# Column passes of the output and down projections retiled to two-row-block by 512-column weight tiles, with per-bank evacuation; matmul order in the feature-major up projection

A Trainium2 kernel in Tile, reviewed for correctness before it was run.

## The reference

~~~python
import math
import jax, jax.numpy as jnp
from jax import lax
import numpy as np
D_MODEL = 2048
BATCH = 1
SEQ = 256
DEPTH = 2
N_HEADS = 32
N_KV_HEADS = 4
HEAD_DIM = D_MODEL // N_HEADS
GROUP = N_HEADS // N_KV_HEADS
Q_DIM = N_HEADS * HEAD_DIM
KV_DIM = N_KV_HEADS * HEAD_DIM
D_FF = 4 * D_MODEL
WINDOW = 128
MOBA_BLOCK = 256
MOBA_TOPK = 3
MOBA_Q_CHUNK = 16
N_A_LAYERS = (DEPTH + 1) // 2
N_B_LAYERS = DEPTH - N_A_LAYERS
RMS_EPS = 1e-6
NEG_INF = -1e30
kernel_name = "yoco_swa_sink_moba_hybrid"
def rmsnorm(x, g):
    xf = x.astype(jnp.float32)
    y = xf * lax.rsqrt(jnp.mean(xf * xf, axis=-1, keepdims=True) + RMS_EPS)
    return (y * g.astype(jnp.float32)).astype(x.dtype)
def alibi_slopes(n):
    return jnp.exp2(-8.0 * jnp.arange(1, n + 1, dtype=jnp.float32) / n)
def sq_relu_mlp(x, w_up, w_down):
    h = jax.nn.relu(x @ w_up)
    return (h * h) @ w_down
def sliding_window_sink_attention(q, k, v, sinks, slopes):
    B, T, H, dh = q.shape
    nb = T // WINDOW
    qb = q.reshape(B, nb, WINDOW, N_KV_HEADS, GROUP, dh)
    kb = k.reshape(B, nb, WINDOW, N_KV_HEADS, dh)
    vb = v.reshape(B, nb, WINDOW, N_KV_HEADS, dh)
    def with_prev(a):
        prev = jnp.concatenate([jnp.zeros_like(a[:, :1]), a[:, :-1]], axis=1)
        return jnp.concatenate([prev, a], axis=2)
    kk, vv = with_prev(kb), with_prev(vb)
    s = jnp.einsum('bnqkgd,bnskd->bkgnqs', qb, kk).astype(jnp.float32) * (1.0 / math.sqrt(dh))
    qi = jnp.arange(WINDOW)[:, None] + WINDOW
    si = jnp.arange(2 * WINDOW)[None, :]
    dist = qi - si
    band = (dist >= 0) & (dist < WINDOW)
    n_idx = jnp.arange(nb)[:, None, None]
    mask = band[None] & ((n_idx > 0) | (si[None] >= WINDOW))
    bias = -slopes[:, :, None, None, None] * dist.astype(jnp.float32)[None, None, None]
    s = jnp.where(mask, s + bias, NEG_INF)
    sink = jnp.broadcast_to(sinks.astype(jnp.float32).reshape(N_KV_HEADS, GROUP, 1, 1, 1),
                            s.shape[:-1] + (1,))
    p = jax.nn.softmax(jnp.concatenate([s, sink], axis=-1), axis=-1)[..., :-1]
    o = jnp.einsum('bkgnqs,bnskd->bnqkgd', p.astype(v.dtype), vv)
    return o.reshape(B, T, H * dh)
def moba_shared_kv_side(x, kv_norm, w_kv_shared):
    B, T, _ = x.shape
    kv = rmsnorm(x, kv_norm) @ w_kv_shared
    k, v = jnp.split(kv, [KV_DIM], axis=-1)
    nblk = -(-T // MOBA_BLOCK)
    pad = nblk * MOBA_BLOCK - T
    def blocks(a):
        a = jnp.pad(a.reshape(B, T, N_KV_HEADS, HEAD_DIM), ((0, 0), (0, pad), (0, 0), (0, 0)))
        return a.reshape(B, nblk, MOBA_BLOCK, N_KV_HEADS, HEAD_DIM).transpose(0, 3, 1, 2, 4)
    kblk, vblk = blocks(k), blocks(v)
    counts = jnp.clip(T - jnp.arange(nblk) * MOBA_BLOCK, 1, MOBA_BLOCK).astype(jnp.float32)
    kmean = (kblk.astype(jnp.float32).sum(axis=3) / counts[:, None]).astype(k.dtype)
    return kblk, vblk, kmean
def moba_attention(q, kblk, vblk, kmean, slopes):
    B, T, H, dh = q.shape
    nblk = kblk.shape[2]
    ks = min(MOBA_TOPK, nblk)
    scale = 1.0 / math.sqrt(dh)
    q5 = q.reshape(B, T, N_KV_HEADS, GROUP, dh)
    gate = jnp.einsum('btkgd,bknd->bkgtn', q5, kmean).astype(jnp.float32)
    qblock = jnp.arange(T) // MOBA_BLOCK
    past = jnp.arange(nblk)[None, :] < qblock[:, None]
    gate = jnp.where(past, gate, NEG_INF)
    _, idx = lax.top_k(gate, ks)
    valid = idx < qblock[:, None]
    nc = T // MOBA_Q_CHUNK
    q_c = q5.reshape(B, nc, MOBA_Q_CHUNK, N_KV_HEADS, GROUP, dh).transpose(1, 0, 3, 4, 2, 5)
    idx_c = jnp.moveaxis(idx.reshape(B, N_KV_HEADS, GROUP, nc, MOBA_Q_CHUNK, ks), 3, 0)
    val_c = jnp.moveaxis(valid.reshape(B, N_KV_HEADS, GROUP, nc, MOBA_Q_CHUNK, ks), 3, 0)
    t0s = jnp.arange(nc, dtype=jnp.int32) * MOBA_Q_CHUNK
    b_ix = jnp.arange(B)[:, None, None, None, None]
    kv_ix = jnp.arange(N_KV_HEADS)[None, :, None, None, None]
    slopes4 = slopes[:, :, None, None]
    slopes5 = slopes[:, :, None, None, None]
    blk_pos = jnp.arange(MOBA_BLOCK)
    def step(args):
        qc, ic, vc, t0 = args
        pos_t = t0 + jnp.arange(MOBA_Q_CHUNK)
        k_sel = kblk[b_ix, kv_ix, ic]
        v_sel = vblk[b_ix, kv_ix, ic]
        s_sel = jnp.einsum('bkgqd,bkgqjsd->bkgqjs', qc, k_sel).astype(jnp.float32) * scale
        dist_sel = (pos_t[:, None, None] - (ic[..., None] * MOBA_BLOCK + blk_pos)).astype(jnp.float32)
        s_sel = jnp.where(vc[..., None], s_sel - slopes5 * dist_sel, NEG_INF)
        s_sel = s_sel.reshape(B, N_KV_HEADS, GROUP, MOBA_Q_CHUNK, ks * MOBA_BLOCK)
        j0 = t0 // MOBA_BLOCK
        k_own = lax.dynamic_index_in_dim(kblk, j0, axis=2, keepdims=False)
        v_own = lax.dynamic_index_in_dim(vblk, j0, axis=2, keepdims=False)
        dist_own = pos_t[:, None] - (j0 * MOBA_BLOCK + blk_pos)[None, :]
        s_own = jnp.einsum('bkgqd,bksd->bkgqs', qc, k_own).astype(jnp.float32) * scale
        s_own = jnp.where(dist_own >= 0, s_own - slopes4 * dist_own.astype(jnp.float32), NEG_INF)
        p = jax.nn.softmax(jnp.concatenate([s_sel, s_own], axis=-1), axis=-1).astype(vblk.dtype)
        p_sel = p[..., :ks * MOBA_BLOCK].reshape(B, N_KV_HEADS, GROUP, MOBA_Q_CHUNK, ks, MOBA_BLOCK)
        p_own = p[..., ks * MOBA_BLOCK:]
        return (jnp.einsum('bkgqjs,bkgqjsd->bkgqd', p_sel, v_sel)
                + jnp.einsum('bkgqs,bksd->bkgqd', p_own, v_own))
    o = lax.map(step, (q_c, idx_c, val_c, t0s))
    return o.transpose(1, 0, 4, 2, 3, 5).reshape(B, T, H * dh)
def setup_inputs(seed: int = 0) -> dict:
    key = jax.random.key(seed)
    ks = jax.random.split(key, 16)
    f32 = jnp.float32
    def w(k, shape, fan_in):
        return jax.random.normal(k, shape, f32) * (fan_in ** -0.5)
    def gain(k, shape):
        return 1.0 + 0.05 * jax.random.normal(k, shape, f32)
    return {
        "x": jax.random.normal(ks[0], (BATCH, SEQ, D_MODEL), f32),
        "w_qkv_a": w(ks[1], (N_A_LAYERS, D_MODEL, Q_DIM + 2 * KV_DIM), D_MODEL),
        "sinks_a": 0.5 * jax.random.normal(ks[2], (N_A_LAYERS, N_HEADS), f32),
        "w_o_a": w(ks[3], (N_A_LAYERS, Q_DIM, D_MODEL), Q_DIM),
        "kv_norm": gain(ks[4], (D_MODEL,)),
        "w_kv_shared": w(ks[5], (D_MODEL, 2 * KV_DIM), D_MODEL),
        "w_q_b": w(ks[6], (N_B_LAYERS, D_MODEL, Q_DIM), D_MODEL),
        "w_o_b": w(ks[7], (N_B_LAYERS, Q_DIM, D_MODEL), Q_DIM),
        "norm_attn_pre": gain(ks[8], (DEPTH, D_MODEL)),
        "norm_attn_post": gain(ks[9], (DEPTH, D_MODEL)),
        "norm_mlp_pre": gain(ks[10], (DEPTH, D_MODEL)),
        "norm_mlp_post": gain(ks[11], (DEPTH, D_MODEL)),
        "w_up": w(ks[12], (DEPTH, D_MODEL, D_FF), D_MODEL),
        "w_down": w(ks[13], (DEPTH, D_FF, D_MODEL), D_FF),
    }
def reference(x, w_qkv_a, sinks_a, w_o_a, kv_norm, w_kv_shared, w_q_b, w_o_b,
              norm_attn_pre, norm_attn_post, norm_mlp_pre, norm_mlp_post, w_up, w_down):
    B, T, _ = x.shape
    slopes = alibi_slopes(N_HEADS).reshape(N_KV_HEADS, GROUP)
    shared = None
    for l in range(DEPTH):
        h = rmsnorm(x, norm_attn_pre[l])
        if l < N_A_LAYERS:
            qkv = h @ w_qkv_a[l]
            q, k, v = jnp.split(qkv, [Q_DIM, Q_DIM + KV_DIM], axis=-1)
            mix = sliding_window_sink_attention(
                q.reshape(B, T, N_HEADS, HEAD_DIM),
                k.reshape(B, T, N_KV_HEADS, HEAD_DIM),
                v.reshape(B, T, N_KV_HEADS, HEAD_DIM),
                sinks_a[l], slopes) @ w_o_a[l]
        else:
            j = l - N_A_LAYERS
            q = (h @ w_q_b[j]).reshape(B, T, N_HEADS, HEAD_DIM)
            kblk, vblk, kmean = shared
            mix = moba_attention(q, kblk, vblk, kmean, slopes) @ w_o_b[j]
        x = x + rmsnorm(mix, norm_attn_post[l])
        h = rmsnorm(x, norm_mlp_pre[l])
        x = x + rmsnorm(sq_relu_mlp(h, w_up[l], w_down[l]), norm_mlp_post[l])
        if l == N_A_LAYERS - 1:
            shared = moba_shared_kv_side(x, kv_norm, w_kv_shared)
    return x
_drawn_inputs = setup_inputs
def setup_inputs(seed=0):
    import zlib
    import numpy as np
    out = dict(_drawn_inputs(seed))
    spreads = {}
    factors = {}
    for name, (base, spread) in spreads.items():
        noise = np.random.default_rng([zlib.crc32(name.encode()), seed]).standard_normal(out[name].shape)
        drawn = base * np.exp(spread * noise) if base else spread * noise
        out[name] = __import__('jax').numpy.asarray(drawn.astype(out[name].dtype))
    for name, factor in factors.items():
        out[name] = (out[name] * factor).astype(out[name].dtype)
    return out
~~~

## The kernel before

This version passed the check below.

~~~python
from contextlib import ExitStack
import numpy as np
import concourse.bass as bass
import concourse.tile as tile
from concourse import mybir
from concourse.masks import make_identity
from concourse._compat import with_exitstack
F32 = mybir.dt.float32
F32R = mybir.dt.float32r
BF16 = mybir.dt.bfloat16
AF = mybir.ActivationFunctionType
ALU = mybir.AluOpType
AX = mybir.AxisListType
P = 128
T = 256
NH = 2
D = 2048
KT = D // P
H = 32
HKV = 4
G = H // HKV
HD = 64
KVD = HKV * HD
FF = 8192
FB = 2048
EPS = 1e-6
STAG = 5
RBUFS = 3
WBUFS = 6
SCORES = (3, 6)
TURNS = ((11, 12), (16, 18))
MIX = 3
WARM = 16
X1_AT = 2
SLOPES = [float(s) for s in np.exp2(-8.0 * np.arange(1, H + 1, dtype=np.float32) / H).astype(np.float32)]
MASKED = -1e32
@with_exitstack
def trunk(ctx: ExitStack, tc: tile.TileContext, x, w_qkv_a, sinks_a, w_o_a, kv_norm, w_kv_shared,
          w_q_b, w_o_b, n_attn_pre, n_attn_post, n_mlp_pre, n_mlp_post, w_up, w_down, out):
    nc = tc.nc
    pool = ctx.enter_context(tc.tile_pool(name="pool", bufs=1))
    psum = ctx.enter_context(tc.tile_pool(name="psum", bufs=4, space=bass.MemoryType.PSUM))
    def bank(tag, name):
        return psum.tile([P, 512], F32, tag=tag, name=name)
    nc.scalar.preload_act_table_set("natural_log_exp_and_others")
    xs = [pool.tile([P, D], F32, tag="res", bufs=2, name=f"x{hf}") for hf in range(NH)]
    def load_x(hf):
        for c in range(4):
            cs = slice(c * 512, (c + 1) * 512)
            nc.sync.dma_start(xs[hf][:, cs], x[0, hf * P:(hf + 1) * P, cs])
    load_x(0)
    ident = pool.tile([P, P], F32, name="ident")
    make_identity(nc, ident)
    warm = bank("a", "warm")
    for i in range(WARM):
        nc.tensor.transpose(warm[:, :P], ident, ident)
    eps = pool.tile([P, 1], F32, name="eps")
    nc.vector.memset(eps, EPS)
    gcol = pool.tile([P, 5 * KT], F32, name="gcol")
    def load_gains(i0, gains):
        n = len(gains) * KT
        raw = pool.tile([n, P], F32, name=f"graw{i0}")
        for i, g in enumerate(gains):
            nc.scalar.dma_start(raw[i * KT:(i + 1) * KT], g.rearrange("(k p) -> k p", p=P))
        ps = bank("b", "gps")
        nc.tensor.transpose(ps[:, :n], raw, ident[:n, :n])
        nc.vector.tensor_copy(gcol[:, i0 * KT:i0 * KT + n], ps[:, :n])
    load_gains(0, [n_attn_pre[0]])
    near = pool.tile([P, T], F32, name="near")
    full = pool.tile([P, T], F32, name="full")
    nc.gpsimd.iota(full, pattern=[[1, T]], base=-P, channel_multiplier=-1,
                   allow_small_or_imprecise_dtypes=True)
    nc.gpsimd.affine_select(out=full, in_=full, pattern=[[-1, T]], compare_op=ALU.is_ge, fill=MASKED,
                            base=P, channel_multiplier=1)
    nc.gpsimd.affine_select(out=near, in_=full, pattern=[[1, T]], compare_op=ALU.is_ge, fill=MASKED,
                            base=-1, channel_multiplier=-1)
    sink = pool.tile([P, H], F32, name="sink")
    nc.gpsimd.dma_start(sink, bass.AP(tensor=sinks_a.tensor, offset=sinks_a.offset, ap=[[0, P], [1, H]]))
    def weights(src, shape, gain=None):
        raw = pool.tile([P, *shape], F32, tag="raw", bufs=RBUFS, name="raw")
        hi = pool.tile([P, *shape], F32R, tag="hi", bufs=WBUFS, name="hi")
        lo = pool.tile([P, *shape], F32R, tag="lo", bufs=WBUFS, name="lo")
        nc.sync.dma_start(raw, src)
        if gain is None:
            nc.scalar.activation(hi, raw, AF.Copy)
            nc.vector.tensor_sub(lo, raw, hi.bitcast(F32))
        else:
            for i in range(shape[0]):
                c = gain[0] * KT + gain[1] + i
                g = gcol[:, c:c + 1]
                nc.scalar.activation(hi[:, i], raw[:, i], AF.Copy, scale=g)
                nc.vector.scalar_tensor_tensor(lo[:, i], raw[:, i], g, hi[:, i].bitcast(F32),
                                               op0=ALU.mult, op1=ALU.subtract)
        return hi, lo
    def rows(w, k0, nk, c0, nc_):
        return w[k0 * P:(k0 + nk) * P, c0:c0 + nc_].rearrange("(k p) n -> p k n", p=P)
    def rstd_of(parts):
        s = pool.tile([P, 6], F32, tag="stat", bufs=12, name="stat")
        nc.vector.reduce_sum(s[:, 0:1], parts, axis=AX.X)
        nc.scalar.activation(s[:, 1:2], s[:, 0:1], AF.Ln, bias=eps, scale=1.0 / D)
        nc.scalar.activation(s[:, 2:3], s[:, 1:2], AF.Exp, scale=-0.5)
        nc.vector.tensor_scalar(s[:, 3:4], s[:, 0:1], 1.0 / D, EPS, op0=ALU.mult, op1=ALU.add)
        nc.vector.scalar_tensor_tensor(s[:, 4:5], s[:, 2:3], s[:, 2:3], s[:, 3:4], op0=ALU.mult, op1=ALU.mult)
        nc.vector.tensor_scalar(s[:, 4:5], s[:, 4:5], -0.5, 1.5, op0=ALU.mult, op1=ALU.add)
        nc.vector.tensor_mul(s[:, 5:6], s[:, 2:3], s[:, 4:5])
        return s[:, 5:6]
    def square_sum(acc, src):
        junk = pool.tile([P, 512], BF16, tag="junk", bufs=2, name="junk")
        nc.scalar.activation(junk, src, AF.Square, accum_out=acc)
    def parts_tile():
        return pool.tile([P, 4], F32, tag="parts", bufs=8, name="parts")
    turned = [None]
    def x_rstd(hf):
        a = parts_tile()
        with tc.issue_after(turned[0]):
            for c in range(4):
                square_sum(a[:, c:c + 1], xs[hf][:, c * 512:(c + 1) * 512])
        return rstd_of(a)
    def add_normed(hf, ug, parts, each):
        r = rstd_of(parts)
        for c in range(4):
            cs = slice(c * 512, (c + 1) * 512)
            nc.vector.scalar_tensor_tensor(xs[hf][:, cs], ug[:, cs], r, xs[hf][:, cs], op0=ALU.mult, op1=ALU.add)
            each(hf, c)
    def to_T(dst, name):
        def each(hf, c):
            if not dst:
                dst.extend(act_tiles("x", name))
            pt = bank("b", f"pt{c}")
            for j in range(4):
                k = 4 * c + j
                nc.tensor.transpose(pt[:, j * P:(j + 1) * P], xs[hf][:, k * P:(k + 1) * P], ident)
            pt4 = pt.rearrange("p (j t) -> p j t", t=P)
            hi = dst[c][:, :, hf * P:(hf + 1) * P]
            turned[0] = nc.scalar.activation(hi, pt4, AF.Copy).ins
            nc.vector.tensor_sub(dst[c][:, :, T + hf * P:T + (hf + 1) * P], pt4, hi.bitcast(F32))
        return each
    def act_tiles(tag, name):
        return [pool.tile([P, 4, 2 * T], F32R, tag=tag, bufs=4, name=f"{name}{i}") for i in range(4)]
    def halves(tiles, k, hf):
        t = tiles[k // 4][:, k % 4]
        return t[:, hf * P:(hf + 1) * P], t[:, T + hf * P:T + (hf + 1) * P]
    def mm_tok(ps, xh, xl, wh, wl, first, last):
        nc.tensor.matmul(ps, xh, wh, start=first, stop=False)
        nc.tensor.matmul(ps, xh, wl, start=False, stop=False)
        nc.tensor.matmul(ps, xl, wh, start=False, stop=last)
    def head_proj(xT, w, c0, gi, second=None):
        acc = [bank("a", f"kv{hf}") for hf in range(NH)]
        def step(hf, i, hl):
            for j in range(2):
                k = 2 * i + j
                mm_tok(acc[hf], *halves(xT, k, hf), hl[0][:, j], hl[1][:, j], k == 0, k == KT - 1)
        n = KT // 2
        head = []
        for i in range(min(STAG, n)):
            head.append(weights(rows(w, 2 * i, 2, c0, 512), (2, 512), (gi, 2 * i)))
            step(0, i, head[i])
            if second and i == X1_AT:
                second()
        for i, hl in enumerate(head):
            step(1, i, hl)
        for i in range(STAG, n):
            hl = weights(rows(w, 2 * i, 2, c0, 512), (2, 512), (gi, 2 * i))
            for hf in range(NH):
                step(hf, i, hl)
        return acc
    def kv_evac(acc, r):
        ks = pool.tile([P, HKV, 2, T], F32R, tag="k", bufs=1, name="ks")
        vs = []
        pk = bank("b", "pk")
        for hf in range(NH):
            kt = pool.tile([P, KVD], F32, tag="kb", bufs=4, name="ktok")
            nc.scalar.activation(kt, acc[hf][:, :KVD], AF.Copy, scale=r[hf])
            v = pool.tile([P, HKV, 2, HD], F32R, tag="v", bufs=2, name="vs")
            src = acc[hf][:, KVD:].rearrange("p (g d) -> p g d", d=HD)
            nc.scalar.activation(v[:, :, 0, :], src, AF.Copy, scale=r[hf])
            nc.vector.scalar_tensor_tensor(v[:, :, 1, :], src, r[hf], v[:, :, 0, :].bitcast(F32),
                                           op0=ALU.mult, op1=ALU.subtract)
            vs.append(v)
            for j in range(2):
                nc.tensor.transpose(pk[:, j * T + hf * P:j * T + (hf + 1) * P], kt[:, j * P:(j + 1) * P], ident)
        for g in range(HKV):
            a = slice((g % 2) * HD, (g % 2) * HD + HD)
            b = slice(HD - (g % 2) * HD, P - (g % 2) * HD)
            src = pk[a, (g // 2) * T:(g // 2 + 1) * T]
            nc.scalar.activation(ks[a, g, 0], src, AF.Copy)
            nc.scalar.activation(ks[b, g, 0], src, AF.Copy)
            nc.vector.tensor_sub(ks[a, g, 1], src, ks[a, g, 0].bitcast(F32))
            nc.vector.tensor_sub(ks[b, g, 1], src, ks[a, g, 0].bitcast(F32))
        return ks, vs
    def q_proj(xT, w, g, gi):
        acc = [bank("a", f"q{i}") for i in range(2)]
        for i in range(KT // 2):
            hi, lo = weights(rows(w, 2 * i, 2, g * 512, 512), (2, 512), (gi, 2 * i))
            for j in range(2):
                k = 2 * i + j
                t = xT[k // 4][:, k % 4]
                for f in range(4):
                    o = acc[f // 2][:, (f % 2) * T:(f % 2 + 1) * T]
                    fs = slice(f * P, (f + 1) * P)
                    nc.tensor.matmul(o, hi[:, j, fs], t[:, :T], start=(k == 0 and f % 2 == 0), stop=False,
                                     skip_group_check=True)
                    nc.tensor.matmul(o, hi[:, j, fs], t[:, T:], start=False, stop=False, skip_group_check=True)
                    nc.tensor.matmul(o, lo[:, j, fs], t[:, :T], start=False, stop=(k == KT - 1),
                                     skip_group_check=True)
                rounds(1)
        qs = []
        for f in range(4):
            src = acc[f // 2][:, (f % 2) * T:(f % 2 + 1) * T]
            q = pool.tile([P, 2, T], F32R, tag="q", bufs=4, name=f"qs{f}")
            for e in range(2):
                a = slice(e * HD, e * HD + HD)
                b = slice(HD - e * HD, P - e * HD)
                nc.scalar.activation(q[a, e], src[a], AF.Copy, scale=0.125)
                nc.vector.scalar_tensor_tensor(q[b, e], src[a], 0.125, q[a, e].bitcast(F32),
                                               op0=ALU.mult, op1=ALU.subtract)
            qs.append(q)
        return qs
    agenda, clock = [], [0]
    def plan(after, fn):
        agenda.append((clock[0] + after, len(agenda), fn))
    def rounds(n):
        for _ in range(n):
            clock[0] += 1
            due = sorted(e for e in agenda if e[0] <= clock[0])
            for e in due:
                agenda.remove(e)
                e[2]()
    def attention(g, qs, ks, vs, oT, dist, with_sink, r, std):
        def scores(qb, hp):
            nk = P * (qb + 1)
            if hp == 0:
                pr[qb] = pool.tile([P, G, T], F32, tag="acc", bufs=2, name="pr")
                st[qb] = pool.tile([P, 5, G], F32, tag="st", bufs=4, name="st")
            ps = bank("b", "sc")
            biases = []
            for e in range(2):
                h = 2 * hp + e
                gh = g * G + h
                o = ps[:, e * T:(e + 1) * T]
                lhs = qs[hp][:, e, qb * P:(qb + 1) * P]
                bias = pool.tile([P, T], F32, tag="bias", bufs=4, name="bias")
                nc.gpsimd.tensor_scalar(bias[:, :nk], dist[:, T - nk:], std[qb], SLOPES[gh], op0=ALU.mult, op1=ALU.mult)
                nc.tensor.matmul(o, lhs, ks[:, g, 0], start=True, stop=False)
                nc.tensor.matmul(o, lhs, ks[:, g, 1], start=False, stop=True)
                biases.append(bias)
            for e, bias in enumerate(biases):
                h = 2 * hp + e
                gh = g * G + h
                o = ps[:, e * T:e * T + nk]
                nc.vector.tensor_tensor_reduce(pr[qb][:, h, :nk], o, bias[:, :nk], r[qb],
                                               sink[:, gh:gh + 1] if with_sink else MASKED,
                                               ALU.add, ALU.max, st[qb][:, 0, h:h + 1])
        def softmax(qb):
            nk = P * (qb + 1)
            mx, nmax, ssum, es, rs = (st[qb][:, i] for i in range(5))
            nc.vector.tensor_scalar(nmax, mx, -1.0, None, op0=ALU.mult)
            if with_sink:
                nc.vector.tensor_sub(es, sink[:, g * G:(g + 1) * G], mx)
                nc.scalar.activation(es, es, AF.Exp)
            for h in range(G):
                p = pr[qb][:, h, :nk]
                nc.scalar.activation(p, p, AF.Exp, bias=nmax[:, h:h + 1], accum_out=ssum[:, h:h + 1])
            if with_sink:
                nc.vector.tensor_add(ssum, ssum, es)
            nc.vector.reciprocal(rs, ssum)
            for h in range(G):
                p = pr[qb][:, h, :nk]
                if h % 4 == 0:
                    nc.scalar.activation(p, p, AF.Copy, scale=rs[:, h:h + 1])
                else:
                    nc.vector.tensor_scalar(p, p, rs[:, h:h + 1], None, op0=ALU.mult)
        def turn(qb, b, kb):
            pt = bank("b", "pT")
            for j in range(4):
                nc.tensor.transpose(pt[:, j * P:(j + 1) * P], pr[qb][:, 4 * b + j, kb * P:(kb + 1) * P], ident)
            ph = pool.tile([P, 512], F32R, tag="pT", bufs=4, name="ph")
            pl = pool.tile([P, 512], F32R, tag="pT", bufs=4, name="pl")
            nc.scalar.activation(ph, pt, AF.Copy)
            nc.vector.tensor_sub(pl, pt, ph.bitcast(F32))
            pT[qb, b, kb] = ph, pl
        def mix(qb, b):
            po = bank("b", "po")
            for kb in range(qb + 1):
                ph, pl = pT.pop((qb, b, kb))
                v = vs[kb][:, g].rearrange("p a d -> p (a d)")
                nc.tensor.matmul(po, v, ph, start=(kb == 0), stop=False)
                nc.tensor.matmul(po, v, pl, start=False, stop=(kb == qb))
            po4 = po.rearrange("p (a e t) -> p a e t", e=2, t=P)
            tmp = pool.tile([P, 2, P], F32, tag="kb", bufs=4, name="otmp")
            o = pool.tile([P, 2, P], F32, tag="kb", bufs=4, name="ofull")
            for e in range(2):
                a = slice(e * HD, e * HD + HD)
                c = slice(HD - e * HD, P - e * HD)
                nc.scalar.activation(tmp[a], po4[c, :, e], AF.Copy)
                nc.vector.tensor_add(o[a], po4[a, :, e], tmp[a])
            hi = oT[g][:, 2 * b:2 * b + 2, qb * P:(qb + 1) * P]
            lo = oT[g][:, 2 * b:2 * b + 2, T + qb * P:T + (qb + 1) * P]
            nc.scalar.activation(hi, o, AF.Copy)
            nc.gpsimd.tensor_sub(lo, o, hi.bitcast(F32))
        pr, st, pT = {}, {}, {}
        for qb in range(2):
            for hp in range(G // 2):
                plan(SCORES[qb] + hp, lambda qb=qb, hp=hp: scores(qb, hp))
            plan(SCORES[qb] + G // 2, lambda qb=qb: softmax(qb))
            for b in range(2):
                for kb in range(qb + 1):
                    plan(TURNS[qb][b] + kb, lambda qb=qb, b=b, kb=kb: turn(qb, b, kb))
                plan(TURNS[qb][b] + qb + MIX, lambda qb=qb, b=b: mix(qb, b))
    def col_pass(xT, w, r0, p, tag, ahead, evac, between=None):
        ps = [[bank(tag, f"o{hf}{c}") for c in range(2)] for hf in range(NH)]
        def step(hf, k, hl):
            for c in range(2):
                cs = slice(c * 512, (c + 1) * 512)
                mm_tok(ps[hf][c], *halves(xT, k, hf), hl[0][:, cs], hl[1][:, cs], k == 0, k == KT - 1)
        tail = []
        for k in range(KT):
            r = r0 + k * P
            hl = weights(w[r:r + P, p * 1024:(p + 1) * 1024], (1024,))
            step(0, k, hl)
            rounds(1)
            if k < KT - ahead:
                step(1, k, hl)
                rounds(1)
            else:
                tail.append((k, hl))
        for c in range(2):
            evac(0, 2 * p + c, ps[0][c])
        if between:
            between()
        for k, hl in tail:
            step(1, k, hl)
        for c in range(2):
            evac(1, 2 * p + c, ps[1][c])
    def o_proj(oT, w, gain, each):
        grow = gain_row(gain)
        ug = accumulators("ug")
        parts = [parts_tile() for _ in range(NH)]
        def evac(hf, c, ps):
            cs = slice(c * 512, (c + 1) * 512)
            square_sum(parts[hf][:, c:c + 1], ps)
            nc.vector.tensor_mul(ug[hf][:, cs], ps, grow[:, cs])
        col_pass(oT, w, 0, 0, "a", 1, evac)
        col_pass(oT, w, 0, 1, "a", STAG, evac, lambda: add_normed(0, ug[0], parts[0], each))
        add_normed(1, ug[1], parts[1], each)
    def mlp(xT, wu, wd, gi, gain, r_of, each):
        grow = gain_row(gain)
        acc = accumulators("mlp")
        parts = [parts_tile() for _ in range(NH)]
        r = rb = None
        nb = FF // FB
        for fb in range(nb):
            hT = act_tiles("o", f"h{fb}")
            for j in range(4):
                c0 = fb * FB + j * 512
                if fb == 0 and j == 0:
                    u = head_proj(xT, wu, c0, gi)
                    r = [r_of(hf) for hf in range(NH)]
                    rb = over_partitions(r)
                    up_tok(u, r, hT[j])
                else:
                    up_feat(xT, wu, c0, gi, rb, hT[j], "b" if j % 2 == 0 else "a")
            def evac(hf, c, ps, fb=fb):
                a = acc[hf][:, c * 512:(c + 1) * 512]
                if fb == 0:
                    nc.scalar.activation(a, ps, AF.Copy)
                else:
                    nc.vector.tensor_add(a, ps, a)
                if fb == nb - 1:
                    square_sum(parts[hf][:, c:c + 1], a)
                    nc.gpsimd.tensor_mul(a, a, grow[:, c * 512:(c + 1) * 512])
            last = fb == nb - 1
            col_pass(hT, wd, fb * FB, 0, "b", 1, evac)
            col_pass(hT, wd, fb * FB, 1, "a", STAG if last else 1, evac,
                     (lambda: add_normed(0, acc[0], parts[0], each)) if last else None)
        add_normed(1, acc[1], parts[1], each)
    def over_partitions(r):
        pr = bank("b", "rbp")
        for hf in range(NH):
            w = pool.tile([P, P], F32, tag="rw", bufs=2, name="rw")
            nc.vector.tensor_copy(w, r[hf].to_broadcast([P, P]))
            nc.tensor.transpose(pr[:, hf * P:(hf + 1) * P], w, ident)
        rb = pool.tile([P, T], F32, tag="rb", bufs=1, name="rb")
        nc.vector.tensor_copy(rb, pr[:, :T])
        return rb
    def up_tok(acc, r, hT):
        for hf in range(NH):
            h = pool.tile([P, 512], F32, tag="pT", bufs=4, name="htok")
            nc.scalar.activation(h, acc[hf], AF.Relu, scale=r[hf])
            nc.vector.tensor_mul(h, h, h)
            pt = bank("b", "hpt")
            for j in range(4):
                nc.tensor.transpose(pt[:, j * P:(j + 1) * P], h[:, j * P:(j + 1) * P], ident)
            pt4 = pt.rearrange("p (j t) -> p j t", t=P)
            hi = hT[:, :, hf * P:(hf + 1) * P]
            nc.scalar.activation(hi, pt4, AF.Copy)
            nc.vector.tensor_sub(hT[:, :, T + hf * P:T + (hf + 1) * P], pt4, hi.bitcast(F32))
    def up_feat(xT, w, c0, gi, rb, hT, tag):
        acc = [bank(tag, f"u{f}") for f in range(4)]
        for i in range(KT // 2):
            hi, lo = weights(rows(w, 2 * i, 2, c0, 512), (2, 512), (gi, 2 * i))
            for f in range(4):
                fs = slice(f * P, (f + 1) * P)
                for j in range(2):
                    k = 2 * i + j
                    t = xT[k // 4][:, k % 4]
                    nc.tensor.matmul(acc[f], hi[:, j, fs], t, start=(k == 0), stop=False, skip_group_check=True)
                    nc.tensor.matmul(acc[f][:, :T], lo[:, j, fs], t[:, :T], start=False, stop=(k == KT - 1),
                                     skip_group_check=True)
        for f in range(4):
            s = pool.tile([P, T], F32, tag="kb", bufs=4, name="us")
            h = pool.tile([P, T], F32, tag="kb", bufs=4, name="uh")
            nc.scalar.activation(s, acc[f][:, T:], AF.Copy)
            nc.vector.tensor_add(s, acc[f][:, :T], s)
            nc.gpsimd.tensor_mul(s, s, rb)
            nc.vector.scalar_tensor_tensor(h, s, 0.0, s, op0=ALU.max, op1=ALU.mult)
            nc.scalar.activation(hT[:, f, :T], h, AF.Copy)
            nc.vector.tensor_sub(hT[:, f, T:], h, hT[:, f, :T].bitcast(F32))
    def gain_row(g):
        t = pool.tile([P, D], F32, tag="k", bufs=1, name="grow")
        nc.scalar.dma_start(t, bass.AP(tensor=g.tensor, offset=g.offset, ap=[[0, P], [1, D]]))
        return t
    def accumulators(name):
        return [pool.tile([P, D], F32, tag="acc", bufs=2, name=f"{name}{hf}") for hf in range(NH)]
    def store(hf, c):
        cs = slice(c * 512, (c + 1) * 512)
        nc.sync.dma_start(out[0, hf * P:(hf + 1) * P, cs], xs[hf][:, cs])
    xT = []
    turn_x = to_T(xT, "xa0")
    for c in range(4):
        turn_x(0, c)
    def second_half():
        load_x(1)
        load_gains(1, [n_mlp_pre[0], kv_norm, n_attn_pre[1], n_mlp_pre[1]])
        for c in range(4):
            turn_x(1, c)
    layers = [(w_qkv_a[0], D, 0, w_qkv_a[0], 0, True, near, w_o_a[0]),
              (w_kv_shared, 0, 2, w_q_b[0], 3, False, full, w_o_b[0])]
    for layer, (w_kv, c_kv, g_kv, w_q, g_q, with_sink, dist, w_o) in enumerate(layers):
        kv = head_proj(xT, w_kv, c_kv, g_kv, second_half if layer == 0 else None)
        r = [x_rstd(hf) for hf in range(NH)]
        std = []
        for hf in range(NH):
            s = pool.tile([P, 1], F32, tag="std", bufs=2, name="std")
            nc.vector.reciprocal(s, r[hf])
            std.append(s)
        ks, vs = kv_evac(kv, r)
        oT = act_tiles("o", f"o{layer}")
        for g in range(HKV):
            attention(g, q_proj(xT, w_q, g, g_q), ks, vs, oT, dist, with_sink, r, std)
        xT = []
        o_proj(oT, w_o, n_attn_post[layer], to_T(xT, f"xm{layer}"))
        xm, xT = xT, []
        mlp(xm, w_up[layer], w_down[layer], 1 + 3 * layer, n_mlp_post[layer], x_rstd,
            to_T(xT, "xa1") if layer == 0 else store)
_INS = ["x", "w_qkv_a", "sinks_a", "w_o_a", "kv_norm", "w_kv_shared", "w_q_b", "w_o_b", "norm_attn_pre",
        "norm_attn_post", "norm_mlp_pre", "norm_mlp_post", "w_up", "w_down"]
_OUTS = [((1, T, D), "float32")]
def kernel(**inputs):
    import concourse.bacc as _bacc
    from concourse.bass_utils import run_bass_kernel_spmd as _run
    nc = _bacc.Bacc("TRN2", target_bir_lowering=False, num_devices=1)
    arrays, args = {}, []
    for name in _INS:
        a = np.ascontiguousarray(inputs[name])
        arrays[f"in_{name}_dram"] = a
        args.append(nc.dram_tensor(f"in_{name}_dram", a.shape, mybir.dt.from_np(a.dtype), kind="ExternalInput").ap())
    for i, (shape, dtype) in enumerate(_OUTS):
        dt = mybir.dt.from_np(np.dtype(dtype))
        args.append(nc.dram_tensor(f"out_{i}_dram", shape, dt, kind="ExternalOutput").ap())
    with tile.TileContext(nc) as tc:
        trunk(tc, *args)
    r = _run(nc, [arrays], core_ids=[0])
    return r.results[0]["out_0_dram"]
~~~

## The change

The column pass used to stream one 128-row by 1024-column weight tile per step and drain its PSUM banks only at the end of each half. It now streams tiles of two row blocks by 512 columns, so the last tiles can be ordered to finish one column bank before the other, and each bank is evacuated as soon as its accumulation ends. The first pass of the attention output projection defers two tiles instead of one. In the feature-major up projection, the two high-part matmuls of a weight tile are issued together, followed by the two low-part ones.

~~~diff
--- before.py
+++ after.py
@@ -308,40 +308,41 @@
                     plan(TURNS[qb][b] + kb, lambda qb=qb, b=b, kb=kb: turn(qb, b, kb))
                 plan(TURNS[qb][b] + qb + MIX, lambda qb=qb, b=b: mix(qb, b))
     def col_pass(xT, w, r0, p, tag, ahead, evac, between=None):
         ps = [[bank(tag, f"o{hf}{c}") for c in range(2)] for hf in range(NH)]
-        def step(hf, k, hl):
-            for c in range(2):
-                cs = slice(c * 512, (c + 1) * 512)
-                mm_tok(ps[hf][c], *halves(xT, k, hf), hl[0][:, cs], hl[1][:, cs], k == 0, k == KT - 1)
+        n = KT // 2
+        def step(hf, i, c, hl):
+            for j in range(2):
+                k = 2 * i + j
+                mm_tok(ps[hf][c], *halves(xT, k, hf), hl[0][:, j], hl[1][:, j], k == 0, k == KT - 1)
+            if i == n - 1:
+                evac(hf, 2 * p + c, ps[hf][c])
+        late = (ahead + 1) // 2
+        tiles = [(i, c) for i in range(n - late) for c in range(2)]
+        tiles += [(i, c) for c in range(2) for i in range(n - late, n)]
         tail = []
-        for k in range(KT):
-            r = r0 + k * P
-            hl = weights(w[r:r + P, p * 1024:(p + 1) * 1024], (1024,))
-            step(0, k, hl)
+        for t, (i, c) in enumerate(tiles):
+            hl = weights(rows(w, r0 // P + 2 * i, 2, p * 1024 + c * 512, 512), (2, 512))
+            step(0, i, c, hl)
             rounds(1)
-            if k < KT - ahead:
-                step(1, k, hl)
+            if t < len(tiles) - ahead:
+                step(1, i, c, hl)
                 rounds(1)
             else:
-                tail.append((k, hl))
-        for c in range(2):
-            evac(0, 2 * p + c, ps[0][c])
+                tail.append((i, c, hl))
         if between:
             between()
-        for k, hl in tail:
-            step(1, k, hl)
-        for c in range(2):
-            evac(1, 2 * p + c, ps[1][c])
+        for i, c, hl in tail:
+            step(1, i, c, hl)
     def o_proj(oT, w, gain, each):
         grow = gain_row(gain)
         ug = accumulators("ug")
         parts = [parts_tile() for _ in range(NH)]
         def evac(hf, c, ps):
             cs = slice(c * 512, (c + 1) * 512)
             square_sum(parts[hf][:, c:c + 1], ps)
             nc.vector.tensor_mul(ug[hf][:, cs], ps, grow[:, cs])
-        col_pass(oT, w, 0, 0, "a", 1, evac)
+        col_pass(oT, w, 0, 0, "a", 2, evac)
         col_pass(oT, w, 0, 1, "a", STAG, evac, lambda: add_normed(0, ug[0], parts[0], each))
         add_normed(1, ug[1], parts[1], each)
     def mlp(xT, wu, wd, gi, gain, r_of, each):
         grow = gain_row(gain)
@@ -402,12 +403,14 @@
             for f in range(4):
                 fs = slice(f * P, (f + 1) * P)
                 for j in range(2):
                     k = 2 * i + j
-                    t = xT[k // 4][:, k % 4]
-                    nc.tensor.matmul(acc[f], hi[:, j, fs], t, start=(k == 0), stop=False, skip_group_check=True)
-                    nc.tensor.matmul(acc[f][:, :T], lo[:, j, fs], t[:, :T], start=False, stop=(k == KT - 1),
+                    nc.tensor.matmul(acc[f], hi[:, j, fs], xT[k // 4][:, k % 4], start=(k == 0), stop=False,
                                      skip_group_check=True)
+                for j in range(2):
+                    k = 2 * i + j
+                    nc.tensor.matmul(acc[f][:, :T], lo[:, j, fs], xT[k // 4][:, k % 4, :T], start=False,
+                                     stop=(k == KT - 1), skip_group_check=True)
         for f in range(4):
             s = pool.tile([P, T], F32, tag="kb", bufs=4, name="us")
             h = pool.tile([P, T], F32, tag="kb", bufs=4, name="uh")
             nc.scalar.activation(s, acc[f][:, T:], AF.Copy)
~~~

## The check

The check is the build for the chip, then a run in the instruction-level simulator with its race detector on. The run must end, and the outputs must be finite and agree with the reference within bounds. The ways it can end:

A. it passes
B. a data race: two accesses to the same memory (SBUF, PSUM or DRAM) that nothing orders, a PSUM bank conflict among them
C. a semaphore race: a wait that different increments can meet, or an increment or clear that is not ordered with a wait and can change what the wait sees
D. deadlock or hang: instructions wait on each other for ever, whether the build finds the cycle, the simulator stops, or the run times out
E. NaN or inf turns up in an output or on the way
F. wrong values: finite, but they differ from the reference by more than the check allows
G. a read of memory that was never written or still holds another tile's data, or an access out of bounds
H. the build refuses the kernel: no space, an operand or instruction that the hardware rules do not allow, or a check of the builder such as low-precision accumulation
I. the chip stops the program with an error

## The review, before the run

**Late writes of `oT` against the column pass (least trusted place).** `o_proj` starts while attention of the last groups is still on the agenda. Every `step` must therefore be traced after the `mix` that writes the rows it reads.
- `mix` falls due at `TURNS[qb][b] + qb + MIX`, which is 14 and 15 for qb 0 and 20 and 22 for qb 1. These are counted from the end of that group's `q_proj`.
- Each earlier group is 8 rounds older. In rounds of pass 0, group 1 needs 4 and 6 for qb 1. Group 2 needs 6 and 7, then 12 and 14. Group 3 needs 14 and 15, then 20 and 22.
- With `ahead`=2, `late`=1 and tile t has i=t//2. `step(0)` runs after 2t rounds and `step(1)` after 2t+1.
- Group 1 (i=2, t=4): `step(1)` after 9, needs 4. For i=3 it is 13, needs 6.
- Group 2 (i=4, t=8): after 16 and 17, needs 6 and 12. For i=5, `step(1)` is after 21, needs 14.
- Group 3 (i=6, t=12): after 24 and 25, needs 14 and 20. For i=7, `step(0)` is after 28, needs 15; its `step(1)` is in the tail after 30, needs 22.

All hold, and the agenda empties at round 22 of 30. Pass 1 finds nothing due.

**Tile order and start/stop flags.**
- With `ahead`=5, `late`=3 gives ten interleaved tiles, then (5,0),(6,0),(7,0),(5,1),(6,1),(7,1). That is sixteen in total, each pair once.
- The tail is (6,0),(7,0),(5,1),(6,1),(7,1). In both halves every bank sees i rising from 0 to 7, so `k == 0` is its first matmul and `k == KT - 1` its last.
- With `ahead`=1 or 2 the order is also rising.
- `evac` runs only under `i == n - 1`, after the stop matmul, once per (hf, c).

**`between`.** `add_normed(0, ...)` needs all four columns of `parts[0]`. Pass 0 gives columns 0 and 1, and `step(0,7,0)` and `step(0,7,1)` of pass 1 give 2 and 3. All are traced before `between()`.

**PSUM.** Four accumulators, each a full bank, fill one tag of four. Attention uses only tag "b" during pass 0. Pass 1 takes its "a" banks as pass 0's evacuations release them, and those depend only on work traced earlier. The ACT and DVE reads of one bank are the same pair as before and are ordered through the tile.

**Weight slots.** `(2, 512)` and `(1024,)` are both 4 KiB per partition, so the space is unchanged. At most five deferred tiles are held against `WBUFS = 6`, and `raw` is released by the split itself. There is no slot cycle.

**Shared tags with earlier evacuation.** `ug` shares "acc" with `pr`, whose last `turn` is at round 19. The first `evac` now comes after 28 rounds, so `ug` still follows it. `grow` shares the single "k" slot with `ks`, whose last scores are at round 9. The scores need nothing from `grow`, so the load simply waits. The MLP accumulators are still first written as `acc[0]`, then `acc[1]`.

**Indices.** `rows(w, r0 // P + 2 * i, 2, p * 1024 + c * 512, 512)` uses row blocks with `r0 = fb * FB`, a multiple of 128. The largest end is 48+16 = 64 blocks, which is 8192 rows. Columns end at 2048. `hl[0][:, j]` is row block 2i+j, matching `halves(xT, k, hf)`.

**Split of the new shape.** `activation(hi, raw)` and `tensor_sub` see contiguous three-dimensional tiles of equal shape. The bitcast keeps the element size.

**`up_feat`.** Only k=0 of the high part starts the bank, over all 512 columns. The second high matmul adds over all 512, and both low ones add to `:T`, already written. The Trainium skill's PSUM page says a matmul with the first flag clears the bank's bits, and no later matmul in this bank sets it. The last low matmul carries the stop.

**Numerics.** In the column pass each output adds the same products in the same k order as before. `up_feat` only swaps neighbouring fp32 additions, a rounding-level change.

A 94%, B 1%, C 0.5%, D 1.5%, E 0.5%, F 1%, G 0.5%, H 0.8%, I 0.2%.
Forecast: A.

## The result

The version passed the check. It also gave the right result on a Trainium2 chip.

## An earlier try

An earlier version of this change read memory that it had not written, or went out of bounds:

~~~text
RuntimeError: Attempt to read data for sbuf tensor parts_2189 (id: 293) accessed memory that's partially uninitialized
~~~

From that version to this one:

~~~diff
--- before.py
+++ after.py
@@ -309,11 +309,13 @@
                 plan(TURNS[qb][b] + qb + MIX, lambda qb=qb, b=b: mix(qb, b))
     def col_pass(xT, w, r0, p, tag, ahead, evac, between=None):
         ps = [[bank(tag, f"o{hf}{c}") for c in range(2)] for hf in range(NH)]
+        n = KT // 2
         def step(hf, i, c, hl):
             for j in range(2):
                 k = 2 * i + j
                 mm_tok(ps[hf][c], *halves(xT, k, hf), hl[0][:, j], hl[1][:, j], k == 0, k == KT - 1)
-        n = KT // 2
+            if i == n - 1:
+                evac(hf, 2 * p + c, ps[hf][c])
         late = (ahead + 1) // 2
         tiles = [(i, c) for i in range(n - late) for c in range(2)]
         tiles += [(i, c) for c in range(2) for i in range(n - late, n)]
@@ -327,14 +329,10 @@
                 rounds(1)
             else:
                 tail.append((i, c, hl))
-        for c in range(2):
-            evac(0, 2 * p + c, ps[0][c])
         if between:
             between()
         for i, c, hl in tail:
             step(1, i, c, hl)
-            if i == n - 1:
-                evac(1, 2 * p + c, ps[1][c])
     def o_proj(oT, w, gain, each):
         grow = gain_row(gain)
         ug = accumulators("ug")
@@ -343,7 +341,7 @@
             cs = slice(c * 512, (c + 1) * 512)
             square_sum(parts[hf][:, c:c + 1], ps)
             nc.vector.tensor_mul(ug[hf][:, cs], ps, grow[:, cs])
-        col_pass(oT, w, 0, 0, "a", 1, evac)
+        col_pass(oT, w, 0, 0, "a", 2, evac)
         col_pass(oT, w, 0, 1, "a", STAG, evac, lambda: add_normed(0, ug[0], parts[0], each))
         add_normed(1, ug[1], parts[1], each)
     def mlp(xT, wu, wd, gi, gain, r_of, each):
~~~

## Which parts matter

Each of these was run through the same check:

- the change without its part at lines 312 to 334 (from `def step(hf, k, hl):`) of the kernel before: passed the check
- the change without its part at lines 343 to 343 (from `col_pass(oT, w, 0, 0, "a", 1, evac)`) of the kernel before: passed the check
- the change without its part at lines 406 to 410 (from `t = xT[k // 4][:, k % 4]`) of the kernel before: passed the check

## Why

**Every column evacuated once.** This is where the earlier try failed. In it, the half-1 evacuation sat in the tail loop, under `if i == n - 1:`. Pass 0 of `o_proj` then ran with `ahead` 1.
- Of the sixteen tiles, the last two are (7,0) at t=14 and (7,1) at t=15. Only t=15 goes to `tail`.
- `step(1, 7, 0, hl)` therefore ran in the main loop, where nothing evacuated half 1. Column 0 of `parts[1]` was never written, nor were the first 512 columns of `ug[1]`.
- `add_normed(1, ug[1], parts[1], each)` reads `parts` first, through `reduce_sum`. That fits the message naming a `parts` tensor as partially uninitialized. The message does not say which layer or which call.

In the final version `evac(hf, 2 * p + c, ps[hf][c])` is inside `step`, under `if i == n - 1:`. Each half meets each (7, c) once, in the loop or in the tail, so for the evacuation it no longer matters which of the two holds the tile.

The runs separate the two edits. With pass 0 left at `ahead` 1 the change still passes, so moving the evacuation is enough. Going from 1 to 2 is not needed for correctness. In the earlier form, `ahead` 2 in pass 0 alone would have put (7,0) and (7,1) in its tail, but the MLP passes at `ahead` 1 would still have skipped half 1's first column. That variant was not run.

**Start, stop and evacuation order.** Each bank sees i rise from 0 to 7. This also holds at `ahead` 5, where `late` is 3 and the list ends (5,0),(6,0),(7,0),(5,1),(6,1),(7,1). So `k == 0` is the bank's first matmul and `k == KT - 1` its last, and `evac` is traced after it. If some order put i=7 before another i in one column, the bank would be evacuated with part of its sum missing. Not run.

**`between` in pass 1.** `add_normed(0, ...)` needs all four columns of `parts[0]`. Pass 0 writes 0 and 1. In pass 1 all sixteen `step(0, ...)` calls come before `between()`, so columns 2 and 3 are written.

**Attention still on the agenda.** Group g of `oT` covers k = 4g to 4g+3. In pass 0, `step(1)` for i=4 is at t=8, after 17 rounds. Group 2's qb=1 `mix` with b=0 is due 20 rounds after its own `q_proj`, which is 12 rounds into the pass. The smallest margin is 5 rounds. It rests on `for i in range(n - late) for c in range(2)` taking both columns of a row block together. With all of column 0 first, i=4 would be t=4, and its `step(1)` would follow 9 rounds. That is before the `mix` that writes its rows, so the read would be of unwritten bytes. Not run.

**Weight slots.** A deferred tile stays live until the tail. At `ahead` 5 that is five of `WBUFS = 6`, so the loop always has a slot to go on with.

**`up_feat`.** Only k=0 of the high part carries `start`, over the whole bank. All later matmuls accumulate, and the low ones go to `:T`, which that first matmul has written. The Trainium skill's page "PSUM — Partial Sum Buffer" says the first flag clears the bits of the whole bank, so a second `start`, on the high matmul of k=1, which writes all 512 columns, would replace the first product in the whole bank. Not run. The version without this part passes too.

**Not settled.** The runs show that the change still passes the check with any one part left out. They do not measure the speed of any part, nor how near the agenda margins are to failing.

## On a chip

The version gave the right result on a Trainium2 chip, so for that run the values are settled. Nothing shown gives its time on the chip, so whether earlier evacuation helps there stays open.

## The review in hindsight

The forecast was right. The deciding step was: "`evac` runs only under `i == n - 1`, after the stop matmul, once per (hf, c)." That is the property the earlier try lacked, and the run with pass 0 left at `ahead` 1 shows that it is sufficient without the other edit.

The round counts for `oT`, the tile list at `ahead` 5 and the slot count all stand up to recounting.

The depth of the checks was uneven. The review gave its longest trace to the agenda and named that the least trusted place, while what had broken in the earlier try was evacuation coverage in half 1. There it wrote out columns only for `parts[0]`. It left `parts[1]` to the general statement and did not trace the evacuation at `ahead` 1, where (7,0) of half 1 finishes in the loop and (7,1) in the tail. Every MLP column pass except the last one of each MLP still uses that setting.

## What to carry to other kernels

When a loop is split into a main part and a deferred tail, list which part holds the last contribution to each output, for every value of the deferral count in use. A finishing action tied to the accumulation's last step moves with that step when the count changes; one placed in only one of the two parts can be skipped.

When the tiles are made to cover fewer columns, a deferral count that covered all columns of the last step may cover only one. Count the writes to each column of a small statistics tile before its reduction, for each half separately.
